# A change to a kernel

A Trainium2 kernel in raw Bass. Each change is traced through the code before it is run; then its result is given, and at the end why.

## The inputs

From the reference program:

~~~python
D_MODEL = 2048
BATCH = 1
SEQ = 256
DEPTH = 2
S5_WIDTH = D_MODEL // 4
S5_GROUP = 16
S5_GROUPS = S5_WIDTH // S5_GROUP
S5_STATE = 64
HEAD_DIM = 64
ATTN_HEADS = 8
ATTN_KV_HEADS = 2
ATTN_WIDTH = ATTN_HEADS * HEAD_DIM
IDX_HEADS = 4
IDX_DIM = 64
TOPK_MAX = 256
Q_BLOCK = 128
SSD_WIDTH = D_MODEL // 2
SSD_HEAD_DIM = 64
SSD_HEADS = SSD_WIDTH // SSD_HEAD_DIM
SSD_GROUPS = 2
SSD_STATE = 128
SSD_CONV = 4
SSD_CHUNK = 128
SSD_XBC = SSD_WIDTH + 2 * SSD_GROUPS * SSD_STATE
MEM_LEN = 256
MEM_HEADS = 4
MEM_WIDTH = MEM_HEADS * HEAD_DIM
N_BRANCH = 4
ROPE_THETA = 500000.0
ROPE_DIM = HEAD_DIM // 4
DEEPNORM_ALPHA = (2 * DEPTH) ** 0.25
DEEPNORM_BETA = (8 * DEPTH) ** -0.25
LN_EPS = 1e-5
RMS_EPS = 1e-5
IN_WIDTH = sum(w for _, w in SPLITS)
kernel_name = "hybrid_s5_dsa_ssd_deepnorm"
~~~

The reference program's inputs, by name, type and shape:

~~~text
x: float32 [1, 256, 2048]
mem: float32 [1, 256, 2048]
positions: int32 [1, 256]
w_in: float32 [2, 2048, 13908]
b_gate: float32 [2, 8192]
s5_lam_re: float32 [2, 32, 64]
s5_lam_im: float32 [2, 32, 64]
s5_log_dt: float32 [2, 32]
s5_b_re: float32 [2, 32, 64, 16]
s5_b_im: float32 [2, 32, 64, 16]
s5_c_re: float32 [2, 32, 16, 64]
s5_c_im: float32 [2, 32, 16, 64]
s5_d: float32 [2, 32, 16]
s5_w_glu: float32 [2, 512, 512]
s5_b_glu: float32 [2, 512]
ssd_conv_w: float32 [2, 4, 1536]
ssd_conv_b: float32 [2, 1536]
ssd_dt_bias: float32 [2, 16]
ssd_a_log: float32 [2, 16]
ssd_d: float32 [2, 16]
ssd_norm_g: float32 [2, 1024]
mem_w_kv: float32 [2, 2048, 512]
w_br_s5: float32 [2, 512, 2048]
w_br_attn: float32 [2, 512, 2048]
w_br_ssd: float32 [2, 1024, 2048]
w_br_mem: float32 [2, 256, 2048]
w_out: float32 [2, 2048, 2048]
ln_g: float32 [2, 2048]
ln_b: float32 [2, 2048]
~~~

## The kernel

This version passes the check below. Parts that the changes do not touch are left out, as marked.

~~~python
import math
from contextlib import ExitStack
import numpy as np
import concourse.bass as bass
from concourse import mybir
F32 = mybir.dt.float32
I32 = mybir.dt.int32
ALU = mybir.AluOpType
ACT = mybir.ActivationFunctionType
AX = mybir.AxisListType
P = 128
D = 2048
SEQ = 256
DEPTH = 2
KT = D // P
MT = SEQ // P
BANK = 512
# ... lines 18 to 21 left out
HD = 64
AH, AKV, IH = 8, 2, 4
TOPK = 64
SSDW, SSDH, SSDN, SSDG = 1024, 16, 128, 2
XBC = SSDW + 2 * SSDG * SSDN
XT = XBC // P
CONV = 4
MEMH = 4
NB = 4
ROPE = 16
# ... lines 32 to 39 left out
GELU_C = math.sqrt(2.0 / math.pi)
# ... lines 41 to 44 left out
KB = (S5W + AH * HD + SSDW + MEMH * HD) // P
SLOT = KB * P
NSLOT = 3
ROPED = AH + AKV + IH + 1
# ... lines 49 to 53 left out
PARAMS = (('lre', PAIRS), ('lim', PAIRS), ('ldt', PAIRS), ('bre', PAIRS * H5), ('bim', PAIRS * H5),
          ('cre', PAIRS * H5), ('cim', PAIRS * H5), ('dsk', PAIRS), ('bglu', S5W // P), ('cw', XT * CONV),
          ('cb', XT), ('dtb', SSDH), ('alog', SSDH), ('dh', SSDH), ('ng', SSDW // P), ('bg', KT * NB))
PW = sum(n for _, n in PARAMS)
# ... lines 58 to 61 left out
    _o += _w
STREAM = ([('u5', i) for i in range(4)] + [('small', 0)] + [('xbc', i) for i in range(XT)]
          + [('tok', i) for i in range(8)] + [('z5', i) for i in range(4)] + [('glu', 0)]
          + [('zssd', i) for i in range(8)] + [('zatt', i) for i in range(4)]
# ... lines 66 to 72 stand in the diff
def build(nc, x, x_t, mem_t, pos, w, par, ln_g, ln_b, out):
    ctx = ExitStack()
    with ctx:
        def sb(name, shape, dt=F32):
            return ctx.enter_context(nc.sbuf_tensor(name, shape, dt))
# ... lines 78 to 82 left out
        xT = sb("xT", [P, KT, SEQ])
        ring = sb("ring", [P, NSLOT, SLOT])
        memT = sb("memT", [P, KT, SEQ])
        merged = memT
        yT = sb("yT", [P, KB, SEQ])
# ... lines 88 to 97 left out
        U = sb("U", [P, PAIRS, C5])
        wide = sb("wide", [P, 2 * D])
        W5 = wide[:, :].rearrange("p (r g n) -> p r g n", r=2, g=PAIRS)
        xs = wide[:, 0:D].rearrange("p (m n) -> p m n", m=MT)
# ... lines 102 to 104 left out
        GD = sb("GD", [P, 2, PAIRS, Q5 + 1, 2 * H5])
        BD = sb("BD", [P, 2, PAIRS, 2 * H5])
# ... lines 107 to 111 left out
        zssd = sflat.rearrange("p (m n) -> p m n", m=MT)
# ... lines 113 to 121 left out
        LG = gflat[:, 0:2 * BANK].rearrange("p (a n) -> p a n", a=2)
# ... lines 123 to 131 left out
        zatt = xflat[:, 0:1024].rearrange("p (f t) -> p f t", f=4)
        qmT = xflat[:, 1024:1536].rearrange("p (f t) -> p f t", f=2)
        kmT = xflat[:, 1536:2048].rearrange("p (f t) -> p f t", f=2)
        zmem = xflat[:, 2048:2560].rearrange("p (f t) -> p f t", f=2)
        vm = xflat[:, 2560:3072].rearrange("p (m n) -> p m n", m=MT)
# ... lines 137 to 139 left out
        Bt = sb("Bt", [P, SSDG, SSDN])
        prev = U[:, :, :].rearrange("p g c -> p (g c)")
        cbT = sb("cbT", [P, MT, SSDG, P])
        seg = sb("seg", [P, 2, BANK])
# ... lines 144 to 148 left out
        tg = sb("tg", [P, 2, NB, SEQ])
# ... lines 150 to 154 left out
        gp = [ctx.enter_context(nc.psum_tensor(f"gp{i}", [P, BANK], F32)) for i in range(4)]
        sp = [ctx.enter_context(nc.psum_tensor(f"sp{i}", [P, BANK], F32)) for i in range(4)]
        slot_full = [sem(f"slot_full{i}") for i in range(NSLOT)]
# ... lines 158 to 175 left out
        def pv(name, rows=P):
            a, b = PO[name]
            return prm[0:rows, a:b]
        def after(eng, s):
            n = [0]
            def link(ins, also=None):
                n[0] += 1
                ins.then_inc(s, 1)
                eng.wait_ge(s, n[0])
            return link
        def signals(eng, step):
            count = {}
            def tell(ins, s):
                count[s.num] = count.get(s.num, 0) + 1
                ins.then_inc(s, 1)
                eng.wait_ge(s, count[s.num])
# ... lines 192 to 204 left out
        with nc.Block() as block:
            @block.sync
            def _(s):
                s.dma_start(posi[:], pos).then_inc(c_in, 16)
                s.dma_start(xT[:], x_t).then_inc(x_in, 16)
# ... lines 210 to 213 left out
            def _(g):
# ... lines 215 to 232 left out
            def _(v):
# ... lines 234 to 247 left out
            def _(a):
# ... lines 249 to 254 left out
        JOBS = ([('u5', i, 1) for i in range(4)] + [('small', 0, 2)] + [('xbc', i, 1) for i in range(XT)]
# ... lines 256 to 258 left out
                + [('zmem', i, 1) for i in range(2)] + [('vmem', 0, 2)])
        START = {}
        nbank = 0
        for name, i, b in JOBS:
            START[name, i] = nbank
            nbank += b
        NPROJ = nbank
        LAST = {('small', 0): AT['small', 0], ('tok', 0): AT['tok', 3], ('tok', 1): AT['tok', 7],
                ('zssd', 0): AT['zssd', 3], ('zssd', 1): AT['zssd', 7], ('vmem', 0): AT['vmem', 1]}
# ... lines 268 to 273 stand in the diff
            return P if sparse and qb == 0 else SEQ
        def steps(c):
            return slice(CONV - 1 + c * P, CONV - 1 + (c + 1) * P)
        dt, da, acs, eacs, dec = (dts[:, i] for i in range(5))
        xdd = mg[:, :, :].rearrange("p a n -> p (a n)")
        with nc.Fori(0, DEPTH) as layer:
            with nc.Block() as block:
                @block.sync
                def _(s):
                    s.dma_start(prm[:], par[bass.ds(layer, 1)].rearrange("a p n -> p (a n)")).then_inc(par_in, 16)
                    for n, (kind, i) in enumerate(STREAM):
                        if n >= NSLOT:
                            s.wait_ge(units_done, n - NSLOT + 1)
                        wd = WIDTH.get(kind, UNIT)
                        src = w[kind][bass.ds(layer, 1), i].rearrange("a p n -> p (a n)")
# ... lines 289 to 295 stand in the diff
                            s.dma_start(lng, ln_g[bass.ds(layer, 1)].to_broadcast([P, D])).then_inc(lng_in, 16)
                            s.dma_start(lnb, ln_b[bass.ds(layer, 1)].to_broadcast([P, D])).then_inc(lnb_in, 16)
                    for m in range(MT):
                        s.wait_ge(ln_done, m + 1)
# ... lines 300 to 302 left out
                def _(g):
# ... lines 304 to 321 left out
                def _(t):
                    def unit(kind, i=0):
                        n = AT[kind, i]
                        t.wait_ge(slot_full[n % NSLOT], 16 * (n // NSLOT + 1))
                        return ring[:, n % NSLOT, :]
                    def bank_free(n):
                        if n >= 4:
                            t.wait_ge(taken, n - 3)
                    def proj_t(kind, i, moving=xT):
                        b = START[kind, i]
                        wt = unit(kind, i)
                        bank_free(b)
                        for k in range(KT):
# ... lines 335 to 341 stand in the diff
                        for j in range(n):
                            wt = unit(kind, i * n + j)
                            for m in range(MT):
                                for k in range(per):
                                    kk = j * per + k
# ... lines 347 to 352 stand in the diff
                        mm.then_inc(done, 1)
                    for i in range(4):
                        proj_t('u5', i)
                    proj_m('small', 0, 1, SMALL)
# ... lines 357 to 363 left out
                    for q in range(4):
                        t.wait_ge(w5_out, 5 + q)
                        for j in range(4):
                            gi = 4 * q + j
                            for r in range(2):
                                mm = t.matmul(sp[q][0:32, j * P:(j + 1) * P], BD[:, r, gi, :],
                                              GD[:, r, gi, 0:Q5, :].rearrange("p j h -> p (j h)"),
                                              start=r == 0, stop=r == 1)
                        mm.then_inc(k5_ps, 1)
                    for i in range(0, 6):
                        proj_t('xbc', i)
                    t.wait_ge(taken, 4)
                    t.wait_ge(k5_out, 4)
                    for q in range(4):
                        r, half = q % 2, q // 2
                        for j in range(8):
                            gi = 8 * half + j
                            mm = t.matmul(sp[q][:, j * C5:(j + 1) * C5], W5[:, r, gi, :], U[:, gi, :],
                                          start=True, stop=True)
                        mm.then_inc(in5_ps, 1)
# ... lines 384 to 392 left out
                    for c in range(MT):
                        for g in range(SSDG):
                            n = c * SSDG + g
                            mm = t.matmul(sp[1][:, n * P:(n + 1) * P], xb[:, 8 + g, steps(c)],
                                          xb[:, 10 + g, steps(c)], start=True, stop=True)
                    mm.then_inc(cb_ps, 1)
                    for n in range(5):
                        if n >= 2:
                            t.wait_ge(xs_out, n - 1)
# ... lines 402 to 407 left out
                    t.wait_ge(xs_out, 5)
                    for half in range(2):
                        for j in range(8):
# ... lines 411 to 413 left out
                            for r in range(2):
                                mm = t.matmul(o, GD[:, r, gi, 1:Q5 + 1, :].rearrange("p j h -> p (j h)"),
                                              ST[:, 0:C5, r, gi], start=False, stop=r == 1)
                        mm.then_inc(y5_ps, 1)
# ... lines 418 to 428 left out
                    wt = unit('glu')
                    t.wait_ge(y5_out, 2)
                    for j in range(4):
                        for k in range(4):
                            mm = t.matmul(sp[2 + j // 2][:, (j % 2) * SEQ:(j % 2 + 1) * SEQ],
                                          wt[:, k * BANK + j * P:k * BANK + (j + 1) * P], y5[:, k, :],
                                          start=k == 0, stop=k == 3)
                    mm.then_inc(units_done, 1)
                    t.wait_ge(qk_out, 4)
                    for qb in range(MT):
                        nk = (qb + 1) * P
                        if qb:
                            t.wait_ge(ix_out, 1)
                        for h in range(IH):
                            r = slice(HD * (h % 2), HD * (h % 2 + 1))
                            mm = t.matmul(sp[h % 2][:, (h // 2) * SEQ:(h // 2) * SEQ + nk],
# ... lines 445 to 527 stand in the diff
                        tiles = keys_of(b) // P
                        for n, (f, half) in enumerate(heads):
                            for s in range(tiles):
                                v = (tok[:, s, C_V + half * HD:C_V + (half + 1) * HD] if sparse else
                                     vm[:, s, (2 * f + half) * HD:(2 * f + half + 1) * HD])
                                blk = n * tiles + s
                                o = n % (len(heads) // 2)
# ... lines 535 to 560 stand in the diff
                        for j in range(4):
                            wt = unit('out', 4 * c + j)
                            for m in range(MT):
                                if j == 0 and c >= 2:
# ... lines 565 to 571 stand in the diff
                        m, q = n // 4, n % 4
                        t.wait_ge(ln_done, m + 1)
                        if n >= 4:
                            t.wait_ge(xt_out, n - 3)
                        four(sp[q], [xtok[:, m, f * P:(f + 1) * P] for f in range(4 * q, 4 * q + 4)], xt_ps)
                @block.scalar
                def _(a):
                    def done(kind, i=0):
                        a.wait_ge(units_done, LAST.get((kind, i), AT[kind, 0] + i) + 1)
                        return START[kind, i]
                    def copy(o, i, **k):
                        return a.activation(o, i, ACT.Copy, **k)
                    a.wait_ge(par_in, 16)
                    a.activation(s5s[:, 0], pv('ldt'), ACT.Exp).then_inc(disc_act, 1)
                    a.wait_ge(disc_arg, 1)
                    a.activation(s5s[:, 1], s5s[:, 1], ACT.Exp)
                    a.activation(dts[:, 5, 0], pv('alog'), ACT.Exp).then_inc(a_step, 1)
                    a.activation(s5s[:, 3:5], s5s[:, 3:5], ACT.Sin).then_inc(disc_act, 1)
                    for i in range(4):
                        b = done('u5', i)
                        for pr in range(4):
                            src = gp[b % 4][32 * pr:32 * pr + 32, 0:SEQ].rearrange("p (c q) -> p q c", q=Q5)
                            for q in range(Q5):
                                ins = copy(U[32 * q:32 * q + 32, 4 * i + pr, :], src[:, q, :])
                        ins.then_inc(taken, 1)
                    b = done('small')
                    for m in range(MT):
                        copy(tok[:, m, 2 * BANK:TOKW], gp[(b + m) % 4][:, 0:SMALL]).then_inc(taken, 1)
                    a.wait_ge(dt_arg, 1)
                    a.activation(dts[:, 6], dts[:, 6], ACT.Exp).then_inc(dt_exp, 1)
# ... lines 602 to 605 left out
                    for q in range(4):
                        a.wait_ge(k5_ps, q + 1)
                        copy(K5[:, q * BANK:(q + 1) * BANK], sp[q][0:32, :]).then_inc(k5_out, 1)
# ... lines 609 to 612 left out
                    for s in range(Q5):
                        ins = copy(T5[32 * s:32 * s + 32, :, 32 * s:P], k5v[:, :, 0:P - 32 * s])
                    ins.then_inc(t5_out, 1)
                    def xbc_evac(i):
                        b = done('xbc', i)
                        copy(xb[:, i, CONV - 1:], gp[b % 4][:, 0:SEQ]).then_inc(taken, 1)
# ... lines 619 to 628 left out
                    for q in range(4):
                        r, half = q % 2, q // 2
# ... lines 631 to 637 left out
                    for i in range(2):
                        b = done('tok', i)
                        for m in range(MT):
                            copy(tok[:, m, i * BANK:(i + 1) * BANK], gp[(b + m) % 4][:]).then_inc(taken, 1)
# ... lines 642 to 644 left out
                    a.activation(dec[:, 0], dec[:, 0], ACT.Exp).then_inc(acs_exp, 1)
                    for n in range(5):
                        a.wait_ge(xs_ps, n + 1)
                        bank = sp[2 + n % 2]
                        (copy(xs[:, n // 2, (n % 2) * BANK:(n % 2 + 1) * BANK], bank[:]) if n < 4 else
                         copy(Bt[:].rearrange("p g n -> p (g n)"), bank[:, 0:SSDG * P])).then_inc(xs_out, 1)
                    def z_evac(bank, cols, dst, th_dst):
                        copy(dst, bank[:, 0:cols])
                        a.activation(th_dst, bank[:, 0:cols], ACT.Tanh, scale=0.5).then_inc(taken, 1)
# ... lines 654 to 656 left out
                    for n in range(4):
                        a.wait_ge(qk_ps, n + 1)
                        m, h = n // 2, n % 2
                        copy(qkT[:, 4 * h:4 * h + 4, m * P:(m + 1) * P],
                             sp[n % 2][:].rearrange("p (f t) -> p f t", f=4)).then_inc(qk_out, 1)
                    a.wait_ge(gelu_arg, 1)
                    a.activation(LG.rearrange("p a n -> p (a n)"), LG.rearrange("p a n -> p (a n)"), ACT.Tanh,
                                 scale=GELU_C).then_inc(gelu_t, 1)
                    a.wait_ge(units_done, AT['glu', 0] + 1)
                    a.wait_ge(half_done, 1)
                    for j in range(4):
# ... lines 668 to 732 stand in the diff
                        copy(xT[:, 4 * q:4 * q + 4, m * P:(m + 1) * P],
                             sp[q][:].rearrange("p (f t) -> p f t", f=4)).then_inc(xt_out, 1)
                    a.wait_ge(xt_out, 8)
                @block.vector
                def _(v):
                    link, tell = signals(v, v_step)
                    tt, ts, stt = v.tensor_tensor, v.tensor_scalar, v.scalar_tensor_tensor
                    v.wait_ge(par_in, 16)
                    lre, lim = pv('lre'), pv('lim')
# ... lines 742 to 832 left out
                    v.wait_ge(taken, b + 2)
# ... lines 834 to 855 left out
                    def conv(i):
                        v.wait_ge(taken, START['xbc', i] + 1)
# ... lines 858 to 875 left out
                    v.wait_ge(taken, START['tok', 1] + 2)
# ... lines 877 to 901 left out
                    v.wait_ge(xs_out, 4)
# ... lines 903 to 912 left out
                    for hf in range(2):
                        v.wait_ge(y5_ps, hf + 1)
                        for j in range(8):
                            gi = 8 * hf + j
                            dst = y5[32 * (gi % 4):32 * (gi % 4) + 32, gi // 4, :].rearrange("p (c q) -> p q c", q=Q5)
                            for q in range(Q5):
                                ins = v.tensor_copy(dst[:, q, :], sp[2 + hf][32 * q:32 * q + 32, j * C5:(j + 1) * C5])
# ... lines 920 to 928 left out
                    v.wait_ge(taken, START['z5', 3] + 1)
# ... lines 930 to 932 left out
                    for qb in range(MT):
                        nk = (qb + 1) * P
                        sc, sm = sco[:, 0:nk], stm[:, 0:nk]
                        v.wait_ge(ix_ps, qb + 1)
                        for h in range(IH):
                            ps = sp[h % 2][:, (h // 2) * SEQ:(h // 2) * SEQ + nk]
                            ins = ts(sm if h else sc, ps, 0.0, wi[:, qb, h:h + 1], ALU.max, ALU.mult)
                            if h == IH - 1:
                                tell(ins, ix_out)
                                v.wait_ge(ix_out, qb + 1)
# ... lines 943 to 946 left out
                        vis = seen[:, SEQ - nk:SEQ]
# ... lines 948 to 950 left out
                            link(v.match_replace(sc, top[:], sc, TAKEN))
                        link(ts(sc, sc, TAKEN / 1.5, MASKED, ALU.is_gt, ALU.mult))
                        link(tt(amask[:, qb, 0:nk], sc, vis, ALU.add))
                    v.wait_ge(glu_t, 4)
# ... lines 955 to 963 stand in the diff
                        if n >= 2:
                            v.wait_ge(yd_ps, n - 1)
                        v.wait_ge(ab_ps, n + 1)
                        link(tt(sg, sp[0][:].rearrange("p (h l) -> p h l", h=4),
                                acs[:, c, 4 * rd:4 * rd + 4].unsqueeze(2).to_broadcast([P, 4, P]), ALU.subtract))
                        tell(tt(sg, sg, maskT[:].unsqueeze(1).to_broadcast([P, 4, P]), ALU.add), seg_done)
                    def seg_mul(n):
                        c, rd = n // 4, n % 4
                        sg = seg[:, n % 2].rearrange("p (h l) -> p h l", h=4)
                        v.wait_ge(seg_exp, n + 1)
                        tell(tt(sg, sg, cbT[:, c, rd // 2].unsqueeze(1).to_broadcast([P, 4, P]), ALU.mult), m_done)
                    def y_in(c):
                        v.wait_ge(yd_ps, 4 * (c + 1))
                        for b in range(2):
                            d = xs[:, c, b * BANK:(b + 1) * BANK]
                            tell(tt(d, d, sp[2 + b][:], ALU.add), yd_out)
                    for n in range(8):
                        seg_arg(n)
                        if n:
# ... lines 983 to 988 stand in the diff
                        tell(tt(tmp, sp[1][:].rearrange("p (h e) -> p h e", e=HD),
                           eacs[:, 1, 8 * g:8 * g + 8].unsqueeze(2).to_broadcast([P, 8, HD]),
                           ALU.mult), yo_out)
# ... lines 992 to 999 stand in the diff
                    link(stt(xsf, xsf, 0.5, zsf, ALU.mult, ALU.mult))
                    for m in range(MT):
                        for g in range(SSDG):
                            y = xs[:, m, g * BANK:(g + 1) * BANK]
                            link(stt(cv.rearrange("p a n -> p (a n)"), y, 1.0, y, ALU.mult, ALU.mult,
                                     accum_out=rms[:, 0, m, g:g + 1]))
                    tell(ts(rms[:, 0], rms[:, 0], 1.0 / BANK, RMS_EPS, ALU.mult, ALU.add), rms_arg)
                    v.wait_ge(rms_pow, 1)
                    for m in range(MT):
                        for g in range(SSDG):
# ... lines 1010 to 1022 stand in the diff
                        v.wait_ge(lg_ps, b + 1)
                        if b >= 2:
# ... lines 1025 to 1031 stand in the diff
                                         amask[:, qb, 0:nk].unsqueeze(1).to_broadcast([P, nh // 2, nk]),
                                         ALU.mult, ALU.add))
                            else:
                                link(ts(lh, ps, ATT_SCALE, None, ALU.mult))
                        tell(v.tensor_reduce(smx[:, 0, b % 2, 0:nh], lg, AX.X, ALU.max, negate=True), lg_out)
                    def normed(b):
                        nk, nh = keys_of(b), len(BATCH[b][2])
                        v.wait_ge(lg_exp, b + 1)
                        link(v.reciprocal(smx[:, 2, b % 2, 0:nh], smx[:, 1, b % 2, 0:nh]))
                        lg = LG[:, b % 2].rearrange("p (h k) -> p h k", h=nh)
                        tell(tt(lg, lg, smx[:, 2, b % 2, 0:nh].unsqueeze(2).to_broadcast([P, nh, nk]),
                           ALU.mult), p_done)
                    def gated(b):
                        sparse, qb, heads = BATCH[b]
                        v.wait_ge(o_ps, b + 1)
                        f, n = heads[0][0], len(heads) // 2
                        z = (zatt if sparse else zmem)[:, f:f + n, qb * P:(qb + 1) * P]
# ... lines 1049 to 1061 stand in the diff
                        v.wait_ge(units_done, AT['branch', d] + 1)
                        v.wait_ge(gate_t, NB * (d + 1))
                        for i in range(2):
                            link(stt(mg[:, i], tg[:, d % 2, 2 * i:2 * i + 2].rearrange("p b n -> p (b n)"), 1.0,
                                     sp[pair + i][:], ALU.add, ALU.mult))
                        link(tt(mg[:, 0], mg[:, 0], mg[:, 1], ALU.add))
                        tell(tt(merged[:, d, :], mg[:, 0, 0:SEQ], mg[:, 0, SEQ:], ALU.add), mg_done)
                        v.wait_ge(mg_done, d + 1)
                    v.wait_ge(ax_done, 1)
                    for c in range(4):
                        v.wait_ge(units_done, AT['out', 4 * c + 3] + 1)
# ... lines 1073 to 1079 stand in the diff
                    v.wait_ge(lnb_in, 16)
                    gf, bf = lng, lnb
                    for m in range(MT):
                        link(v.bn_aggr(mv[:, m, 0:2], st6[:, m].rearrange("p c s -> p (c s)")))
                        tell(ts(mv[:, m, 2:3], mv[:, m, 1:2], LN_EPS, None, ALU.add), var_done)
# ... lines 1085 to 1091 left out
def kernel(**inputs):
# ... lines 1093 to 1126 left out
    def state(m):
        rest = m.shape[3:]
        m = m.reshape((DEPTH, PAIRS, 2, P5) + rest)
        return np.moveaxis(m, 1, 3).reshape(DEPTH, P, -1)
# ... lines 1131 to 1164 left out
~~~

## The check

Each version is built for the chip and then run in the instruction-level simulator with its race detector on. The run must end, and the outputs must be finite and agree with the reference within bounds. A version can fail by a data race, a semaphore race, a deadlock, NaN or inf, wrong values, a read of memory that it has not written, or a refusal by the build. The simulator fills memory that was never written with NaN and refuses most reads of bytes that still belong to an earlier tile. The race detector takes semaphore waits and drains, with what follows from them, as order. Queue order serves between TensorE's matmuls and transposes, except in the row-tile case below; on another engine it does not order a compute instruction's write after an earlier compute instruction's read, whatever the distance. It also counts as data races, when nothing orders them, two engines on one PSUM bank and 32-partition quadrant, reads included; two matmuls from different row tiles of one tiling mode into one bank and quadrant; and two Pool instructions in which different Q7 cores both read or both write the same 16 partitions, the cores being counted from each operand's start partition. A wait on an engine's compute instruction covers its earlier compute instructions. Most reads of SBUF or PSUM bytes last written under another tensor's name are refused, padding included.

## Change 1, to the kernel above

~~~diff
--- before.py
+++ after.py
@@ -66,7 +66,9 @@
           + [('qmem', i) for i in range(2)] + [('kmem', i) for i in range(2)] + [('zmem', i) for i in range(2)]
           + [('vmem', i) for i in range(2)])
 for _d in range(KT):
-    STREAM += [('gate', NB * _d + _b) for _b in range(NB)] + [('branch', _d)]
+    STREAM += [('gate', NB * _d + _b) for _b in range(NB)]
+    if _d:
+        STREAM += [('branch', 0), ('branch', 1)] if _d == 1 else [('branch', _d)]
 STREAM += [('out', i) for i in range(16)]
 AT = {u: n for n, u in enumerate(STREAM)}
 WIDTH = {'small': KT * SMALL, 'branch': SLOT}
@@ -268,6 +270,7 @@
         BATCH = ([(True, 0, [(2 * j, 0), (2 * j + 1, 0), (2 * j, 1), (2 * j + 1, 1)]) for j in range(2)]
                  + [(True, 1, [(j, 0), (j, 1)]) for j in range(4)]
                  + [(False, qb, [(j, 0), (j, 1)]) for qb in range(MT) for j in range(2)])
+        NSPARSE = sum(sparse for sparse, _, _ in BATCH)
         KOF = [(0, 4), (4, 8), (8, 16), (16, 18)]
         def keys_of(b):
             sparse, qb, _ = BATCH[b]
@@ -289,7 +292,7 @@
                         s.dma_start(ring[:, n % NSLOT, 0:wd], src).then_inc(slot_full[n % NSLOT], 16)
                         if n == 3:
                             s.dma_start(memT[:], mem_t).then_inc(mem_in, 16)
-                        if n == AT['gate', NSLOT + 1]:
+                        if n == AT['gate', NSLOT + 2 * NB]:
                             s.wait_ge(ys_ps, 4)
                             s.dma_start(xtok, out.rearrange("(m p) n -> p m n", p=P)).then_inc(x_in, 16)
                             s.wait_ge(o_ps, len(BATCH))
@@ -335,7 +338,7 @@
                             mm = t.matmul(gp[b % 4][:, 0:SEQ], wt[:, k * P:(k + 1) * P], moving[:, k, :],
                                           start=k == 0, stop=k == KT - 1)
                         mm.then_inc(units_done, 1)
-                    def proj_m(kind, i, n, cols, src=xT):
+                    def proj_m(kind, i, n, cols, src=xT, then=lambda j: None):
                         b = START[kind, i]
                         per = KT // n
                         bank_free(b + 1)
@@ -347,6 +350,7 @@
                                     mm = t.matmul(gp[(b + m) % 4][:, 0:cols], src[:, kk, m * P:(m + 1) * P],
                                                   wt[:, k * cols:(k + 1) * cols], start=kk == 0, stop=kk == KT - 1)
                             mm.then_inc(units_done, 1)
+                            then(j)
                     def four(out_bank, tiles, done):
                         for j, tile in enumerate(tiles):
                             mm = t.transpose(out_bank[:, j * P:(j + 1) * P], tile, ident[:])
@@ -445,83 +449,69 @@
                                           qkT[r, 5 + h // 2, qb * P:(qb + 1) * P], qkT[r, 7, 0:nk],
                                           start=True, stop=True)
                         mm.then_inc(ix_ps, 1)
-                    for i in range(2):
-                        proj_m('zssd', i, 4, BANK)
-                    t.wait_ge(xdt_done, 1)
-                    t.wait_ge(xs_out, 5)
-                    t.wait_ge(glu_t, 4)
-                    for g in range(SSDG):
-                        t.matmul(sp[2 + g][:], Bt[:, g, :], xdd[:, g * BANK:(g + 1) * BANK], start=True,
-                                 stop=True).then_inc(st_ps, 1)
-                    t.wait_ge(ix_out, 2)
                     def diag(n):
                         c, rd = n // 4, n % 4
                         t.wait_ge(m_done, n + 1)
+                        if n == 4:
+                            t.wait_ge(yd_out, 2)
                         for j in range(4):
                             h = 4 * rd + j
                             mm = t.matmul(sp[2 + h // 8][:, (h % 8) * HD:(h % 8 + 1) * HD],
                                           seg[:, n % 2, j * P:(j + 1) * P], xdt[:, c, h * HD:(h + 1) * HD],
                                           start=True, stop=True)
                         mm.then_inc(yd_ps, 1)
-                    t.wait_ge(st_out, 2)
-                    for n in range(8):
+                    def ssd_round(n):
                         if n:
                             t.wait_ge(seg_done, n)
+                        else:
+                            t.wait_ge(ix_out, 2)
+                            t.wait_ge(st_out, 2)
                         for j in range(4):
                             h = 4 * (n % 4) + j
                             mm = t.matmul(sp[0][:, j * P:(j + 1) * P], da[:, n // 4, h:h + 1].to_broadcast([P, P]),
                                           tri[:], start=True, stop=True)
                         mm.then_inc(ab_ps, 1)
-                        if n == 5:
-                            t.wait_ge(yd_out, 2)
                         if n:
                             diag(n - 1)
-                    for g in range(SSDG):
+                    def carried(g):
                         if g:
                             t.wait_ge(yo_out, 1)
                         t.matmul(sp[1][:], xb[:, 10 + g, steps(1)], prev[:, g * BANK:(g + 1) * BANK],
                                  start=True, stop=True).then_inc(yo_ps, 1)
+                    def state():
+                        t.wait_ge(xdt_done, 1)
+                        t.wait_ge(xs_out, 5)
+                        t.wait_ge(glu_t, 4)
+                        for g in range(SSDG):
+                            t.matmul(sp[2 + g][:], Bt[:, g, :], xdd[:, g * BANK:(g + 1) * BANK], start=True,
+                                     stop=True).then_inc(st_ps, 1)
+                    proj_m('zssd', 0, 4, BANK, then=lambda j: state() if j == 0 else ssd_round(j - 2) if j > 1 else None)
+                    proj_m('zssd', 1, 4, BANK, then=lambda j: ssd_round(j + 2))
+                    proj_t('zatt', 0)
+                    ssd_round(6)
+                    proj_t('zatt', 1)
+                    ssd_round(7)
+                    proj_t('zatt', 2)
+                    carried(0)
                     diag(7)
-                    for i in range(4):
-                        proj_t('zatt', i)
+                    proj_t('zatt', 3)
+                    carried(1)
                     for i in range(2):
                         proj_t('qmem', i)
-                    t.wait_ge(mem_in, 16)
-                    for i in range(2):
-                        proj_t('kmem', i, memT)
-                    for i in range(2):
-                        proj_t('zmem', i)
-                    proj_m('vmem', 0, 2, MEMH * HD, memT)
-                    t.wait_ge(yd_out, 4)
-                    for n in range(4):
-                        t.wait_ge(ys_done, n // 2 + 1)
-                        if n >= 2:
-                            t.wait_ge(ys_out, n - 1)
-                        h = 4 * (n % 2)
-                        four(sp[2 + n % 2], [xs[:, n // 2, (h + j) * P:(h + j + 1) * P] for j in range(4)], ys_ps)
-                    t.wait_ge(ys_out, 4)
-                    t.wait_ge(yo_out, 2)
-                    t.wait_ge(taken, NPROJ)
                     def logits(b):
                         sparse, qb, heads = BATCH[b]
                         nk = keys_of(b)
-                        if b >= 2:
-                            t.wait_ge(lg_out, b - 1)
+                        if b:
+                            t.wait_ge(lg_out, b)
                         for n, (f, half) in enumerate(heads):
                             r = slice(HD * half, HD * (half + 1))
                             q = (qkT if sparse else qmT)[r, f, qb * P:(qb + 1) * P]
                             k = qkT[r, 4, 0:nk] if sparse else kmT[r, f, 0:nk]
                             c = (n % (len(heads) // 2)) * nk
-                            mm = t.matmul(gp[2 * (b % 2) + half][:, c:c + nk], q, k, start=True, stop=True)
+                            mm = t.matmul(sp[half][:, c:c + nk], q, k, start=True, stop=True)
                         mm.then_inc(lg_ps, 1)
-                    logits(0)
-                    for b, (sparse, qb, heads) in enumerate(BATCH):
-                        if b + 1 < len(BATCH):
-                            logits(b + 1)
-                        t.wait_ge(p_done, b + 1)
-                        if b:
-                            t.wait_ge(pt_out, b)
-                        four(sp[2], [LG[:, b % 2, j * P:(j + 1) * P] for j in range(4)], pt_ps)
+                    def weighted(b):
+                        sparse, qb, heads = BATCH[b]
                         t.wait_ge(pt_out, b + 1)
                         if b:
                             t.wait_ge(o_out, b)
@@ -535,26 +525,73 @@
                                 mm = t.matmul(sp[3][HD * half:HD * (half + 1), o * P:(o + 1) * P], v,
                                               pT[:, b % 2, blk * P:(blk + 1) * P], start=s == 0, stop=s == tiles - 1)
                         mm.then_inc(o_ps, 1)
-                    t.wait_ge(s5_done, 1)
-                    t.wait_ge(o_out, len(BATCH))
+                    def attend(b):
+                        if b < len(BATCH):
+                            t.wait_ge(p_done, b + 1)
+                            if b:
+                                t.wait_ge(pt_out, b)
+                            four(sp[2], [LG[:, b % 2, j * P:(j + 1) * P] for j in range(4)], pt_ps)
+                        if b:
+                            weighted(b - 1)
+                        if b + 1 < len(BATCH):
+                            if b == NSPARSE - 1:
+                                t.wait_ge(taken, START['kmem', 1] + 1)
+                            elif b == NSPARSE:
+                                t.wait_ge(taken, NPROJ)
+                            logits(b + 1)
+                    def ys_turn(m):
+                        t.wait_ge(ys_done, m + 1)
+                        for q in range(2):
+                            if m:
+                                t.wait_ge(ys_out, q + 1)
+                            four(sp[2 + q], [xs[:, m, (4 * q + j) * P:(4 * q + j + 1) * P] for j in range(4)], ys_ps)
+                    t.wait_ge(yo_out, 2)
+                    logits(0)
+                    proj_t('kmem', 0, memT)
+                    t.wait_ge(yd_out, 4)
+                    attend(0)
+                    proj_t('kmem', 1, memT)
+                    attend(1)
+                    for i in range(2):
+                        proj_t('zmem', i)
+                        attend(2 + i)
+                    proj_m('vmem', 0, 2, MEMH * HD, memT, then=lambda j: attend(4 + j))
+                    def branch(d):
+                        pair = 2 * (d % 2)
+                        wt = unit('branch', d)
+                        if d >= 2:
+                            t.wait_ge(mg_done, d - 1)
+                        elif d == 0:
+                            t.wait_ge(s5_done, 1)
+                            t.wait_ge(ys_out, 4)
+                        for b, (lo, hi) in enumerate(KOF):
+                            for k in range(lo, hi):
+                                mm = t.matmul(sp[pair + b // 2][:, (b % 2) * SEQ:(b % 2 + 1) * SEQ],
+                                              wt[:, k * P:(k + 1) * P], yT[:, k, :], start=k == lo, stop=k == hi - 1)
+                        mm.then_inc(units_done, 1)
                     for d in range(KT):
-                        pair = 2 * (d % 2)
+                        pair = 2 * ((d + 1) % 2)
                         for b in range(NB):
                             wt = unit('gate', NB * d + b)
+                            if d < 2 and b == 0:
+                                t.wait_ge(taken, NPROJ - 2 + 2 * d)
                             if b == 0 and d >= 2:
                                 t.wait_ge(gate_t, NB * (d - 1))
                             for k in range(KT):
                                 mm = t.matmul(gp[pair + b // 2][:, (b % 2) * SEQ:(b % 2 + 1) * SEQ],
                                               wt[:, k * P:(k + 1) * P], xT[:, k, :], start=k == 0, stop=k == KT - 1)
                             mm.then_inc(units_done, 1)
-                        wt = unit('branch', d)
-                        if d >= 2:
-                            t.wait_ge(mg_done, d - 1)
-                        for b, (lo, hi) in enumerate(KOF):
-                            for k in range(lo, hi):
-                                mm = t.matmul(sp[pair + b // 2][:, (b % 2) * SEQ:(b % 2 + 1) * SEQ],
-                                              wt[:, k * P:(k + 1) * P], yT[:, k, :], start=k == lo, stop=k == hi - 1)
-                        mm.then_inc(units_done, 1)
+                            n = NSPARSE + NB * d + b
+                            if n <= len(BATCH):
+                                attend(n)
+                            elif n <= len(BATCH) + MT:
+                                if n == len(BATCH) + 1:
+                                    t.wait_ge(o_out, len(BATCH))
+                                ys_turn(n - len(BATCH) - 1)
+                        if d == 0:
+                            continue
+                        for dd in ([0, 1] if d == 1 else [d]):
+                            branch(dd)
                     t.wait_ge(mg_done, KT)
                     t.wait_ge(gate_t, NB * KT)
                     for c in range(4):
@@ -565,7 +602,7 @@
                                     t.wait_ge(res_done, 2 * (c - 2) + m + 1)
                                 for k in range(4):
                                     kk = 4 * j + k
-                                    mm = t.matmul(gp[2 * (c % 2) + m][:], merged[:, kk, m * P:(m + 1) * P],
+                                    mm = t.matmul(gp[2 * ((c + 1) % 2) + m][:], merged[:, kk, m * P:(m + 1) * P],
                                                   wt[:, k * BANK:(k + 1) * BANK], start=kk == 0, stop=kk == KT - 1)
                             mm.then_inc(units_done, 1)
                     for n in range(8):
@@ -668,65 +705,93 @@
                         a.activation(pT[:, j // 2, (j % 2) * SEQ:(j % 2 + 1) * SEQ],
                                      sp[2 + j // 2][:, (j % 2) * SEQ:(j % 2 + 1) * SEQ], ACT.Tanh, scale=0.5,
                                      bias=bgh[:, KT * NB + j:KT * NB + j + 1]).then_inc(glu_t, 1)
+                    for g in range(SSDG):
+                        a.wait_ge(st_ps, g + 1)
+                        copy(prev[:, g * BANK:(g + 1) * BANK], sp[2 + g][:]).then_inc(st_out, 1)
                     a.wait_ge(z_done, 1)
                     tgf = tg[:].rearrange("p a b n -> p (a b n)").rearrange("p (m n) -> p m n", m=MT)
-                    for i in range(2):
+                    def seg_act(n):
+                        a.wait_ge(seg_done, n + 1)
+                        a.activation(seg[:, n % 2], seg[:, n % 2], ACT.Exp).then_inc(seg_exp, 1)
+                    def zssd_evac(i):
                         b = done('zssd', i)
                         for m in range(MT):
                             z_evac(gp[(b + m) % 4], BANK, zssd[:, m, i * BANK:(i + 1) * BANK],
                                    tgf[:, m, i * BANK:(i + 1) * BANK])
-                    for g in range(SSDG):
-                        a.wait_ge(st_ps, g + 1)
-                        copy(prev[:, g * BANK:(g + 1) * BANK], sp[2 + g][:]).then_inc(st_out, 1)
-                    for n in range(8):
-                        a.wait_ge(seg_done, n + 1)
-                        a.activation(seg[:, n % 2], seg[:, n % 2], ACT.Exp).then_inc(seg_exp, 1)
-                    a.wait_ge(z_done, 2)
-                    for i in range(4):
+                    def zatt_evac(i):
                         b = done('zatt', i)
                         z_evac(gp[b % 4], SEQ, zatt[:, i, :], tg[:, 0, i, :])
+                    seg_act(0)
+                    zssd_evac(0)
+                    for n in range(1, 5):
+                        seg_act(n)
+                    zssd_evac(1)
+                    seg_act(5)
+                    a.wait_ge(z_done, 2)
+                    zatt_evac(0)
+                    seg_act(6)
+                    zatt_evac(1)
+                    seg_act(7)
+                    zatt_evac(2)
+                    zatt_evac(3)
                     for i in range(2):
                         b = done('qmem', i)
                         copy(qmT[:, i, :], gp[b % 4][:, 0:SEQ]).then_inc(taken, 1)
-                    for i in range(2):
-                        b = done('kmem', i)
-                        copy(kmT[:, i, :], gp[b % 4][:, 0:SEQ]).then_inc(taken, 1)
-                    for i in range(2):
-                        b = done('zmem', i)
-                        z_evac(gp[b % 4], SEQ, zmem[:, i, :], tg[:, 1, i, :])
-                    b = done('vmem')
-                    for m in range(MT):
-                        copy(vm[:, m, :], gp[(b + m) % 4][:, 0:MEMH * HD]).then_inc(taken, 1)
-                    ng = pv('ng')
-                    for n in range(4):
-                        a.wait_ge(ys_ps, n + 1)
-                        for j in range(4):
-                            f = 4 * (n % 2) + j
-                            ins = copy(yT[:, 8 + f, (n // 2) * P:(n // 2 + 1) * P], sp[2 + n % 2][:, j * P:(j + 1) * P],
-                                       scale=ng[:, f:f + 1])
-                        ins.then_inc(ys_out, 1)
-                    for b, (sparse, qb, heads) in enumerate(BATCH):
-                        nk = keys_of(b)
+                    def softmax(b):
+                        nh, nk = len(BATCH[b][2]), keys_of(b)
                         a.wait_ge(lg_out, b + 1)
-                        for n in range(len(heads)):
+                        for n in range(nh):
                             v = LG[:, b % 2, n * nk:(n + 1) * nk]
                             ins = a.activation(v, v, ACT.Exp, bias=smx[:, 0, b % 2, n:n + 1],
                                                accum_out=smx[:, 1, b % 2, n:n + 1])
                         ins.then_inc(lg_exp, 1)
+                    def turned(b):
                         a.wait_ge(pt_ps, b + 1)
                         if b >= 2:
                             a.wait_ge(o_ps, b - 1)
                         copy(pT[:, b % 2], sp[2][:]).then_inc(pt_out, 1)
-                    for d in range(KT):
-                        if d >= 2:
-                            a.wait_ge(mg_done, d - 1)
-                        else:
-                            a.wait_ge(z_done, 3)
-                        for b in range(NB):
+                    def gate_tanh(d, b):
+                        for b in (b, b + 1):
                             a.wait_ge(units_done, AT['gate', NB * d + (b | 1)] + 1)
-                            a.activation(tg[:, d % 2, b, :], gp[2 * (d % 2) + b // 2][:, (b % 2) * SEQ:(b % 2 + 1) * SEQ],
+                            a.activation(tg[:, d % 2, b, :], gp[2 * ((d + 1) % 2) + b // 2][:, (b % 2) * SEQ:(b % 2 + 1) * SEQ],
                                          ACT.Tanh, scale=0.5,
                                          bias=bgh[:, NB * d + b:NB * d + b + 1]).then_inc(gate_t, 1)
+                    ng = pv('ng')
+                    def ys_evac(m):
+                        for q in range(2):
+                            a.wait_ge(ys_ps, 2 * m + q + 1)
+                            for j in range(4):
+                                f = 4 * q + j
+                                ins = copy(yT[:, 8 + f, m * P:(m + 1) * P], sp[2 + q][:, j * P:(j + 1) * P],
+                                           scale=ng[:, f:f + 1])
+                            ins.then_inc(ys_out, 1)
+                    for n in range(NSPARSE):
+                        softmax(n)
+                        if n < 2:
+                            b = done('kmem', n)
+                            copy(kmT[:, n, :], gp[b % 4][:, 0:SEQ]).then_inc(taken, 1)
+                        elif n < 4:
+                            b = done('zmem', n - 2)
+                            z_evac(gp[b % 4], SEQ, zmem[:, n - 2, :], tg[:, 1, n - 2, :])
+                        turned(n)
+                    b = done('vmem')
+                    for m in range(MT):
+                        copy(vm[:, m, :], gp[(b + m) % 4][:, 0:MEMH * HD]).then_inc(taken, 1)
+                    for n in range(NSPARSE, len(BATCH)):
+                        softmax(n)
+                        if n == NSPARSE + 1:
+                            a.wait_ge(z_done, 4)
+                            gate_tanh(0, 0)
+                        turned(n)
+                    gate_tanh(0, 2)
+                    ys_evac(0)
+                    gate_tanh(1, 0)
+                    ys_evac(1)
+                    gate_tanh(1, 2)
+                    for d in range(2, KT):
+                        a.wait_ge(mg_done, d - 1)
+                        gate_tanh(d, 0)
+                        gate_tanh(d, 2)
                     for n in range(8):
                         m, q = n // 4, n % 4
                         a.wait_ge(xt_ps, n + 1)
@@ -955,9 +1020,6 @@
                     link(stt(yf, pT.rearrange("p a n -> p (a n)"), 1.0, yf, ALU.add, ALU.mult))
                     tell(stt(yT[:, 0:4, :].rearrange("p a t -> p (a t)"), yf, 0.25, zf, ALU.mult,
                         ALU.mult), s5_done)
-                    v.wait_ge(taken, START['zssd', 1] + 2)
-                    zsf = zssd.rearrange("p m n -> p (m n)")
-                    tell(stt(zsf, tg[:].rearrange("p a b n -> p (a b n)"), 1.0, zsf, ALU.add, ALU.mult), z_done)
                     def seg_arg(n):
                         c, rd = n // 4, n % 4
                         sg = seg[:, n % 2].rearrange("p (h l) -> p h l", h=4)
@@ -983,6 +1045,12 @@
                             seg_mul(n - 1)
                         if n == 4:
                             y_in(0)
+                        if n == 5:
+                            v.wait_ge(taken, START['zssd', 1] + 2)
+                            zsf = zssd.rearrange("p m n -> p (m n)")
+                            tell(stt(zsf, tg[:].rearrange("p a b n -> p (a b n)"), 1.0, zsf, ALU.add, ALU.mult),
+                                 z_done)
+                    seg_mul(7)
                     for g in range(SSDG):
                         v.wait_ge(yo_ps, g + 1)
                         tmp = cv.rearrange("p a n -> p (a n)").rearrange("p (h e) -> p h e", e=HD)
@@ -992,8 +1060,6 @@
                         v.wait_ge(yo_out, g + 1)
                         d = x4[:, 1, 8 * g:8 * g + 8]
                         link(tt(d, d, tmp, ALU.add))
-                        if g == 0:
-                            seg_mul(7)
                     y_in(1)
                     v.wait_ge(yd_out, 4)
                     v.wait_ge(z_done, 2)
@@ -1010,13 +1076,10 @@
                             y = xs[:, m, g * BANK:(g + 1) * BANK]
                             ins = ts(y, y, rms[:, 1, m, g:g + 1], None, ALU.mult)
                         tell(ins, ys_done)
-                    v.wait_ge(taken, START['zmem', 1] + 1)
+                    v.wait_ge(taken, START['zatt', 3] + 1)
                     zaf = zatt[:].rearrange("p a t -> p (a t)")
                     zmf = zmem[:].rearrange("p a t -> p (a t)")
-                    link(stt(zaf, tg[:, 0].rearrange("p b n -> p (b n)"), 1.0, zaf, ALU.add, ALU.mult))
-                    tell(stt(zmf, tg[:, 1, 0:2].rearrange("p b n -> p (b n)"), 1.0, zmf, ALU.add,
-                        ALU.mult), z_done)
-                    v.wait_ge(z_done, 3)
+                    tell(stt(zaf, tg[:, 0].rearrange("p b n -> p (b n)"), 1.0, zaf, ALU.add, ALU.mult), z_done)
                     def scaled(b):
                         sparse, qb, heads = BATCH[b]
                         nk, nh = keys_of(b), len(BATCH[b][2])
@@ -1025,7 +1088,7 @@
                             v.wait_ge(pt_ps, b - 1)
                         lg = LG[:, b % 2].rearrange("p (h k) -> p h k", h=nh)
                         for half in range(2):
-                            ps = gp[2 * (b % 2) + half][:, 0:SEQ].rearrange("p (h k) -> p h k", k=nk)
+                            ps = sp[half][:, 0:SEQ].rearrange("p (h k) -> p h k", k=nk)
                             lh = lg[:, half * nh // 2:(half + 1) * nh // 2]
                             if sparse:
                                 link(stt(lh, ps, ATT_SCALE,
@@ -1049,13 +1112,15 @@
                         k = KOF[1 if sparse else 3][0]
                         tell(stt(yT[:, k + f:k + f + n, qb * P:(qb + 1) * P], sp[3][:, 0:n * P].rearrange("p (f t) -> p f t", f=n),
                             0.5, z, ALU.mult, ALU.mult), o_out)
-                    scaled(0)
                     for b in range(len(BATCH)):
-                        if b + 1 < len(BATCH):
-                            scaled(b + 1)
+                        scaled(b)
                         normed(b)
                         if b:
                             gated(b - 1)
+                        if b == NSPARSE - 1:
+                            v.wait_ge(taken, START['zmem', 1] + 1)
+                            tell(stt(zmf, tg[:, 1, 0:2].rearrange("p b n -> p (b n)"), 1.0, zmf, ALU.add,
+                                ALU.mult), z_done)
                     gated(len(BATCH) - 1)
                     for d in range(KT):
                         pair = 2 * (d % 2)
@@ -1073,7 +1138,7 @@
                         for m in range(MT):
                             n = MT * c + m
                             xv = xtok[:, m, c * BANK:(c + 1) * BANK]
-                            tell(stt(xv, gp[2 * (c % 2) + m][:], 0.5, xv, ALU.mult, ALU.add), res_done)
+                            tell(stt(xv, gp[2 * ((c + 1) % 2) + m][:], 0.5, xv, ALU.mult, ALU.add), res_done)
                             v.wait_ge(res_done, n + 1)
                             link(v.bn_stats(st6[:, m, c, :], xv))
                     v.wait_ge(lng_in, 16)
~~~

### Trace

1. The hunks in order:
 - STREAM: `('branch', 0)` moves behind gates 4..7, next to `('branch', 1)`. This changes ring slots.
 - `NSPARSE` is new and equals 6; `len(BATCH)` is 10.
 - sync: the xtok load moves from `AT['gate', 4]` to `AT['gate', 11]`.
 - `proj_m` gains a `then` callback.
 - TensorE: SSD rounds are spread among the zssd and zatt projections. Logits move from gp to sp[0]/sp[1]. Attention is woven through the kmem, zmem, vmem and gate projections, and the ys transposes go after it. Gate banks use `(d + 1) % 2`.
 - out: gp pairs are swapped in the matmul and later in the vector read.
 - ScalarE: evacuations, softmax, gate tanh and ys evacuations are reordered; `z_done` is awaited up to 4.
 - VectorE: the zssd gating moves to n == 5, `seg_mul(7)` moves ahead of the yo loop, zatt and zmem gating are split, and `scaled` reads sp and loses its lookahead.

2. Does the ring order match consumption? TensorE takes gates 0..3, `continue`, gates 4..7, then `for dd in ([0, 1] if d == 1 else [d])`. STREAM has the same order, so `AT` agrees. At gate 11 sync waits for `ys_ps` 4 ahead of the xtok load, and for `o_ps` 10 behind it. With `n = NSPARSE + NB * d + b`, attend(10) runs after gate 4, ys_turn(0) after gate 5 and ys_turn(1) after gate 6. All precede gate 11 and need no unit behind it, so there is no cycle.

3. SSD rounds, deadlock question. zssd 0 runs state at j=0, round 0 at j=2 and round 1 at j=3. zssd 1 runs rounds 2..5. Round 1 raises `ab_ps` to 2, then diag(0) waits for `m_done` 1. VectorE does seg_arg(1), then seg_mul(0), which needs `seg_exp` 1 from seg_act(0), placed before zssd_evac(0). Round 2 needs `seg_exp` 2, behind zssd_evac(0), whose units are already done. Round 5 runs diag(4), needing seg_act(4), ahead of zssd_evac(1). Round 6 needs seg_act(5), behind zssd_evac(1), whose `units_done` was raised before `then(3)`. VectorE at n == 5 waits for that evacuation, then tells `z_done` 2 before ScalarE's zatt_evac(0). Round 7 needs seg_act(6), after zatt_evac(0). The last diag needs seg_act(7), after zatt_evac(1). This closes.

4. SSD banks. Round 0 waits for `ix_out` 2 and `st_out` 2 before sp[0], and diag then uses sp[2]/sp[3]. Each later ab write waits for `seg_done`. diag(4) waits for `yd_out` 2, given by y_in(0), which itself needs only `yd_ps` 4 from diag(3) in round 4. carried(1) waits for `yo_out` 1. No overlap remains.

5. TensorE before attention: `t.wait_ge(yo_out, 2)` precedes logits(0). VectorE's seg_arg(7) read of sp[0] and its sp[1] reads precede that signal. sp[2]/sp[3] are freed by `t.wait_ge(yd_out, 4)` before attend(0). For b > 0, `t.wait_ge(lg_out, b)` covers scaled(b-1), which read both sp banks. These accesses are ordered.

6. The removed TensorE block, wait by wait:
 - `xdt_done`, `xs_out` 5 and `glu_t` 4 are now in state().
 - `ix_out` 2 and `st_out` 2 are in round 0.
 - `yd_out` 4 and `yo_out` 2 surround logits(0).
 - `ys_done` and `ys_out` are in ys_turn; `ys_out` 4 is in branch(0).
 - `taken` NPROJ is at b == 6 in attend and at d == 1 in the gates.
 - `s5_done` is in branch(0); `o_out` 10 is ahead of ys_turn(0).
 - `t.wait_ge(mem_in, 16)` stood ahead of `proj_t('kmem', i, memT)`. No added line holds it.

7. Is the memT read ordered some other way? The writer is `s.dma_start(memT[:], mem_t).then_inc(mem_in, 16)`, issued on sync after unit 3. The first reader is `proj_t('kmem', 0, memT)`, with `moving[:, k, :]` equal to memT. In between TensorE waits for `slot_full`, `taken`, `yo_out` and `lg_out`. Each `slot_full` counts a ring DMA, not this one. Units issued after it come from the same sync queue, but the Trainium skill's DMA page says that completion is not FIFO per issuing engine, and that only the full 16 means that all data landed. Sharing the queue with later ring loads does not by itself give order. Sync's waits for `units_done` do not wait for memT either. The printed ScalarE and VectorE waits that lead to kmem, such as `st_ps`, `seg_done`, `z_done` and `yd_ps`, concern compute results. Nothing printed on any engine waits for `mem_in`.

8. Could an unprinted wait cover it? Some TensorE, ScalarE and VectorE lines are left out, and nothing is assumed about them. In the printed code the only wait was the deleted one. The data would probably have landed by kmem, so values and NaN need not show it. The detector asks for order rather than timing, and here are a DMA write to memT and a TensorE read with no wait for `mem_in` between them.

9. Attention weave, cycles. Softmax(0), kmem 0 evacuation, turned(0): TensorE issues logits(0), kmem 0, attend(0), in matching order. zmem 0 and 1 precede attend(2) and attend(3), and ScalarE evacuates them between softmax and turned. vmem's two halves carry attend(4) and attend(5); ScalarE evacuates vmem after turned(5). VectorE tells `z_done` 4 after gated(4), whose `o_ps` 5 comes from weighted(4) in attend(5). ScalarE at batch 7 waits for `z_done` 4 and gates 0 and 1, issued before attend(7). No cycle.

10. Gate banks. Jobs total 42 banks: zmem holds 38 and 39, in gp[2] and gp[3]; vmem holds 40 and 41, in gp[0] and gp[1]. Gate d=0 uses pair 2 and waits for `taken` 40; d=1 uses pair 0 and waits for 42. Gate d=15 uses pair 0. out c=0 uses pair 2 after `gate_t` 64, and VectorE's residual read has the same `(c + 1) % 2`. sp for the branches: branch(0) waits for `ys_out` 4, after `o_out` 10, so both sp pairs are free.

11. tg reuse. zatt_evac(0) writes tg[:, 0] after `z_done` 2. zmem writes tg[:, 1] behind that same wait. gate_tanh(0, 0) waits for `z_done` 4, after the zatt and zmem gating reads. For d >= 2 `mg_done` d-1 covers the reuse. This is ordered.

12. Weighing: the schedule, banks and counts close. The access in doubt is the memT read in `proj_t('kmem', 0, memT)`, whose `mem_in` wait was lost when the block was rewritten. By this count it is unordered on every schedule, whatever the timing. The forecast is a data race on memT in SBUF, between the sync DMA's write and TensorE's first kmem matmul. The remaining doubt is a wait in unprinted lines.

Verdict before the run: it fails with a data race (chance of passing: 7 in 100).

### Result

The version passed the check.

## Why change 1 passed

A near version failed with a data race:

~~~text
PsumBankConflict: PSUM bank conflict (core 0): Activation READ(gp0) and the earlier PE WRITE(gp0) both use PSUM bank 0, partitions 0-31, and nothing orders them: the earlier instruction is PE instruction #1015 and engine Activation is only synchronized with PE instructions through #1004.
Prior Instruction I-2634 :  PE Matmult out=[dt.float32@gp0_set:[[512, 128], [1, 256]]] in=[dt.float32@xT_set+1024:[[4096, 128], [1, 256]], dt.float32@ring_set+5120:[[6912, 128], [1, 128]]] start_tensor_calc=False stop_tensor_calc=False tile_size=(128, 128) tile_position=(0, 0) 
[cut]
~~~

From that version to this one:

~~~diff
--- before.py
+++ after.py
@@ -571,7 +571,9 @@
                         mm.then_inc(units_done, 1)
                     for d in range(KT):
-                        pair = 2 * (d % 2)
+                        pair = 2 * ((d + 1) % 2)
                         for b in range(NB):
                             wt = unit('gate', NB * d + b)
+                            if d < 2 and b == 0:
+                                t.wait_ge(taken, NPROJ - 2 + 2 * d)
                             if b == 0 and d >= 2:
                                 t.wait_ge(gate_t, NB * (d - 1))
@@ -601,5 +603,5 @@
                                 for k in range(4):
                                     kk = 4 * j + k
-                                    mm = t.matmul(gp[2 * (c % 2) + m][:], merged[:, kk, m * P:(m + 1) * P],
+                                    mm = t.matmul(gp[2 * ((c + 1) % 2) + m][:], merged[:, kk, m * P:(m + 1) * P],
                                                   wt[:, k * BANK:(k + 1) * BANK], start=kk == 0, stop=kk == KT - 1)
                             mm.then_inc(units_done, 1)
@@ -752,5 +754,5 @@
                         for b in (b, b + 1):
                             a.wait_ge(units_done, AT['gate', NB * d + (b | 1)] + 1)
-                            a.activation(tg[:, d % 2, b, :], gp[2 * (d % 2) + b // 2][:, (b % 2) * SEQ:(b % 2 + 1) * SEQ],
+                            a.activation(tg[:, d % 2, b, :], gp[2 * ((d + 1) % 2) + b // 2][:, (b % 2) * SEQ:(b % 2 + 1) * SEQ],
                                          ACT.Tanh, scale=0.5,
                                          bias=bgh[:, NB * d + b:NB * d + b + 1]).then_inc(gate_t, 1)
@@ -1137,5 +1139,5 @@
                             n = MT * c + m
                             xv = xtok[:, m, c * BANK:(c + 1) * BANK]
-                            tell(stt(xv, gp[2 * (c % 2) + m][:], 0.5, xv, ALU.mult, ALU.add), res_done)
+                            tell(stt(xv, gp[2 * ((c + 1) % 2) + m][:], 0.5, xv, ALU.mult, ALU.add), res_done)
                             v.wait_ge(res_done, n + 1)
                             link(v.bn_stats(st6[:, m, c, :], xv))
~~~

The easiest place to break is the first gate unit. `vmem` holds banks 40 and 41 of 42, so it sits in `gp[0]` and `gp[1]`. ScalarE copies it out only after `turned(5)`. TensorE reaches gate 0 before `attend(6)`, whose `t.wait_ge(taken, NPROJ)` therefore comes too late for that gate.

The near version wrote gate 0 to `gp[0]`. Its message fits. `ring_set+5120` is slot 2 (4608) plus 512, and `xT_set+1024` is also k = 4. PE #1004 is likely the last transpose of `attend(5)`. Four weighted matmuls, two logits and five gate matmuls then reach #1015. The Activation read is the `vm` copy, the only ScalarE read of `gp[0]` after `turned(5)` that does not first wait for a gate unit.

Here `pair = 2 * ((d + 1) % 2)` sends gate 0 to `gp[2]`, last held by `zmem` bank 38. Its evacuation precedes `turned(2)`, that of bank 39 in `gp[3]` precedes `turned(3)`, and `weighted(3)` waits for `turned(3)`. The `d == 1` gates reuse `gp[0]` after `attend(6)` has waited for 42. The added `taken` waits for 40 and 42 state order that already follows, so the bank swap is the protection.

The bank rule comes from the message and the Trainium skill. Why the memT load raised no report is not printed. Later loads on the sync queue likely order it: the DMA page says that each SDMA engine's increment lands only after every earlier write from that engine, and TensorE waits for the full counts of later 128-partition loads in `slot_full`. The pass settles nothing for a chip.

The trace in hindsight. The forecast was wrong. Step 7 is right that `t.wait_ge(mem_in, 16)` was removed, and that the skill denies FIFO completion. It also lists `lg_out` among the TensorE waits ahead of `proj_t('kmem', 0, memT)`, which is false: the first `lg_out` wait is in `attend(0)`, after that projection. Step 12 turned the missing wait into "unordered on every schedule", although step 8 had left unprinted lines open. The claim was likely wrong on the printed code itself, by the `slot_full` waits for later loads, and the left-out lines needed that reservation besides. The near run has the same missing wait, and its report names a later gate matmul instead.

Step 10 has the right banks: 42 in all, `zmem` at 38 and 39, `vmem` at 40 and 41. It credits the `taken` waits and misses that `weighted(3)` and `attend(6)` already imply them. It also does not say that without the swap gate 0 would hit `gp[0]` ahead of the `vm` copy, the real risk.

To carry over. When projections and later phases sharing PSUM banks are interleaved, list for each first write into a bank its last reader and the wait issued before that write. A missing wait on a DMA's own semaphore is a reason to look for another order, and forecasting a detector report from it needs every line that could order the access, waits for the full counts of later DMAs on the same queue and the same SDMA engines included.
